# A change to a kernel

A Trainium2 kernel in raw Bass. Each change is traced through the code before it is run; then its result is given, and at the end why.

## The inputs

From the reference program:

~~~python
D_MODEL = 1024
BATCH = 1
SEQ = 256
DEPTH = 2
GRID_W = 64
CTX_LEN = 256
EPS = 1e-6
N_BRANCH = 4
BRANCH_W = 512
POOL_GROUPS = 4
POOL_GC = BRANCH_W // POOL_GROUPS
POOL_WINDOWS = (2, 4, 8, 16)
DIFF_HEADS = 4
DIFF_DH = 64
DIFF_DV = BRANCH_W // DIFF_HEADS
DIFF_QBLOCK = 128
ROPE_BASE = 10000.0
SGU_GROUPS = 4
SGU_GC = BRANCH_W // SGU_GROUPS
SGU_CHUNK = 128
NA_HEADS = 8
NA_DH = BRANCH_W // NA_HEADS
NA_WIN_R = 8
NA_WIN_C = 16
N_EXPERTS = 16
EC_CAPACITY = 2
D_EXPERT = 1024
COL_SIZES = (
    DIFF_HEADS * 2 * DIFF_DH,
    BRANCH_W,
    BRANCH_W,
    BRANCH_W,
    DIFF_HEADS * 2 * DIFF_DH,
    BRANCH_W,
    BRANCH_W,
    BRANCH_W,
    BRANCH_W,
    N_BRANCH * D_MODEL,
)
KV_COLS = sum(COL_SIZES[:4])
IN_COLS = sum(COL_SIZES)
kernel_name = "hybrid_gated_branch_dit_block"
_drawn_inputs = setup_inputs
def setup_inputs(seed: int = 0) -> dict:
    key = jax.random.key(seed)
    ks = jax.random.split(key, 24)
    nrm = lambda k, shape, s: jax.random.normal(k, shape, jnp.float32) * s
    D, L, E, F = D_MODEL, DEPTH, N_EXPERTS, D_EXPERT
    return {
        'x': nrm(ks[0], (BATCH, SEQ, D), 1.0),
        'c': nrm(ks[1], (BATCH, D), 1.0),
        'ctx': nrm(ks[2], (BATCH, CTX_LEN, D), 1.0),
        'c_ctx': nrm(ks[3], (D,), 1.0),
        'w_mod': nrm(ks[4], (L, D, 6 * D), 0.5 * D ** -0.5),
        'b_mod': nrm(ks[5], (L, 6 * D), 0.02),
        'norm1_g': 1.0 + nrm(ks[6], (L, D), 0.02),
        'norm2_g': 1.0 + nrm(ks[7], (L, D), 0.02),
        'w_in': nrm(ks[8], (L, D, IN_COLS), D ** -0.5),
        'pool_w': nrm(ks[9], (L, POOL_GROUPS, POOL_GC, POOL_GC), POOL_GC ** -0.5),
        'pool_scale': 1.0 + nrm(ks[10], (L, BRANCH_W), 0.1),
        'diff_lambda': nrm(ks[11], (L, 4, DIFF_DH), 0.1),
        'diff_subln_g': 1.0 + nrm(ks[12], (L, DIFF_DV), 0.02),
        'sgu_norm_g': 1.0 + nrm(ks[13], (L, BRANCH_W), 0.02),
        'sgu_w': nrm(ks[14], (L, SGU_GROUPS, SGU_CHUNK, SGU_CHUNK), SGU_CHUNK ** -0.5),
        'sgu_b': 1.0 + nrm(ks[15], (L, SGU_GROUPS, SGU_CHUNK), 0.1),
        'na_rpb': nrm(ks[16], (L, NA_HEADS, 2 * NA_WIN_R - 1, 2 * NA_WIN_C - 1), 0.1),
        'w_br': nrm(ks[17], (L, N_BRANCH, BRANCH_W, D), BRANCH_W ** -0.5),
        'w_out': nrm(ks[18], (L, D, D), D ** -0.5),
        'router_w': nrm(ks[19], (L, D, E), D ** -0.5),
        'moe_w1': nrm(ks[20], (L, E, D, F), D ** -0.5),
        'moe_w3': nrm(ks[21], (L, E, D, F), D ** -0.5),
        'moe_w2': nrm(ks[22], (L, E, F, D), F ** -0.5),
        'final_g': 1.0 + nrm(ks[23], (D,), 0.02),
    }
def setup_inputs(seed=0):
    import zlib
    import numpy as np
    out = dict(_drawn_inputs(seed))
    spreads = {}
    factors = {'norm1_g': 5.33,
     'norm2_g': 5.848,
     'diff_lambda': 3.451,
     'diff_subln_g': 8.0,
     'sgu_norm_g': 8.0,
     'sgu_b': 3.22,
     'na_rpb': 8.0,
     'final_g': 2.908}
    for name, (base, spread) in spreads.items():
        noise = np.random.default_rng([zlib.crc32(name.encode()), seed]).standard_normal(out[name].shape)
        drawn = base * np.exp(spread * noise) if base else spread * noise
        out[name] = __import__('jax').numpy.asarray(drawn.astype(out[name].dtype))
    for name, factor in factors.items():
        out[name] = (out[name] * factor).astype(out[name].dtype)
    return out
~~~

## The kernel

This version passes the check below. Parts that the changes do not touch are left out, as marked.

~~~python
import math
from contextlib import ExitStack
import numpy as np
import concourse.bass as bass
from concourse import mybir
D = 1024
T = 256
L = 2
GRID_W = 64
NBR = 4
E = 16
CAP = 2 * T // E
# ... lines 13 to 16 left out
KD = D // 128
MQ = 256
PQ = D // MQ
NEG = -1.0e30
NSLOT = 6
ESLOT = 12
EXTRA = NSLOT // 2
GROUPS = [("su", "f", 3584), ("sv", "t", 4096), ("pz", "f", 3072), ("dk", "f", 0), ("dv", "t", 512),
          ("nk", "f", 1024), ("nv", "t", 1536), ("dq", "f", 2048), ("nq", "f", 2560)]
KV = ("dk", "dv", "nk", "nv")
# ... lines 27 to 31 left out
MERGE_ORDER = (0, 2, 1, 3)
C_ID, C_FLIP, C_PERM = 0, 128, 256
# ... lines 34 to 41 stand in the diff
P_ALL = 1929
S_N1, S_N2, S_C, S_B = 0, 16, 32, 48
S_ALL = S_B + 4 * KD * L
def shape_constants():
    c = np.zeros((128, C_ALL), np.float32)
    p = np.arange(128)
    c[:, C_ID:C_ID + 128] = np.eye(128)
    c[:, C_FLIP:C_FLIP + 128] = np.eye(128)[::-1]
    c[p ^ 16, C_PERM + p] = 1.0
    nf = 16
    inv = (10000.0 ** (-np.arange(nf, dtype=np.float32) / nf)).astype(np.float32)
    t = np.arange(T)
    pos = np.stack([(t // GRID_W), (t % GRID_W)]).astype(np.float32)
    f = p % 64
    ang = pos[f // 32] * inv[f % 16][:, None]
    c[:, C_COS:C_COS + T] = np.cos(ang.astype(np.float32))
    c[:, C_SIN:C_SIN + T] = np.sin(ang.astype(np.float32)) * np.where(f % 32 < 16, -1.0, 1.0)[:, None]
    c[:, C_TRI:C_TRI + 128] = p[:, None] <= p[None, :]
    c[:, C_ONE:C_ONE + 128] = 1.0
    c[:, C_IOTA:C_IOTA + CAP] = 1.0 + np.arange(CAP)
    col = 63 - p % 64
    start = np.clip(col - NA_C // 2, 0, GRID_W - NA_C)
# ... lines 64 to 73 stand in the diff
        c[:, C_CNT + g * 16 + 8:C_CNT + g * 16 + 16] = 1.0 / n[-8:].astype(np.float32)
    return c
class Signal:
    def __init__(self, sem, per_layer):
        self.sem, self.per_layer = sem, per_layer
    def at(self, layer, count):
        return self.sem, sum(self.per_layer[:layer]) + count
def streams(l):
    return 2 if l < L - 1 else 1
# ... lines 83 to 89 left out
def w_units(l):
    units, later, nw, na, nt = [], [], 0, 0, 0
    for i, (name, kind, col) in enumerate(GROUPS):
        wide = name in KV or streams(l) == 2
        tiles = 4 if wide else 2
        for ch in range(4):
# ... lines 96 to 101 left out
                units.append(dict(kind="part", name=name, ch=ch, q=q, banks=[(nw + m) % 4 for m in range(tiles)]))
# ... lines 103 to 121 left out
    return u["kind"] == "w" or (u["kind"] == "part" and u["ch"] < 3) or (u["kind"] == "tile" and u["last"])
# ... lines 123 to 127 left out
def tr_units(l):
# ... lines 129 to 137 left out
                units.append(dict(kind="p", b=i - 1, a=1, by="dve", slot=i))
    for t, u in enumerate(units):
# ... lines 140 to 147 stand in the diff
    half, slots = NBR * KD // 2, attention_slots(l)
    steps = []
    for n in range(2 * half):
        u = dict(n=n, p=n // KD, v=n % KD, att=[], mod=[])
# ... lines 152 to 159 stand in the diff
    mods = [("mod", m) for m in u["mod"]]
    events = [("gates", 0)] + mods[:-1] + [("gates", 1)] + mods[-1:] + [("proj", None)]
    n, k, order = len(u["att"]), len(events), []
    for i, e in enumerate(events):
# ... lines 164 to 168 left out
def build(nc, A, out):
# ... lines 170 to 174 left out
    ctx = ExitStack()
    with ctx:
        def sb(name, shape, dt=f32, where=ctx):
            return where.enter_context(nc.sbuf_tensor(name, shape, dt))
        def signal(name, *per_layer):
            return Signal(ctx.enter_context(nc.semaphore(name)), list(per_layer))
        def counter(name):
            return ctx.enter_context(nc.semaphore(name))
        ring = sb("ring", [128, NSLOT, 1024])
        x = sb("x", [128, 4, D])
        with ExitStack() as rounded:
            arena_r = sb("arena_r", [128, 8, 2048], f32r, rounded)
            nab_r = sb("nab_r", [128, 8 * 6 * GRID_W], f32r, rounded)
        arena = sb("arena", [128, 8, 2048])
        nab_all = sb("nab", [128, 8 * 6 * GRID_W])
# ... lines 190 to 196 stand in the diff
        modp = sb("modp", [128, 2, MQ])
        modA = sb("modA", [128, 2, 2, KD])
        modB = sb("modB", [128, 2, 2, KD])
# ... lines 200 to 215 left out
        PS = ctx.enter_context(nc.psum_tensor("PS", [128, 8, 512], f32))
# ... lines 217 to 233 left out
        g1b = unit_of(6).rearrange("p (a b) -> p a b", a=2)
        htmp = unit_of(6).rearrange("p (a b) -> p a b", a=4)
        g2r = unit_of(7)[:, 0:D]
# ... lines 237 to 259 left out
        half = small[:, 12:16]
# ... lines 261 to 271 left out
        at = work[:, 4:6, :]
# ... lines 273 to 275 left out
        NT = [2 * streams(l) for l in range(L)]
# ... lines 277 to 280 left out
        extra_loaded = [counter(f"extra_loaded{i}") for i in range(EXTRA)]
        extra_used = counter("extra_used")
        consts_loaded = counter("consts_loaded")
# ... lines 284 to 304 stand in the diff
        xn_ready = signal("xn_ready", *NN)
        xt_ready = signal("xt_ready", 8, 8)
# ... lines 307 to 328 left out
        BL = [attention_blocks(l) for l in range(L)]
        NB = [len(b) for b in BL]
# ... lines 331 to 338 left out
        pv = signal("pv", *NB)
# ... lines 340 to 417 left out
        items, item_at = [], {}
        def item(kind, l, idx, release):
            item_at[kind, l, idx] = (len(items) % NSLOT, len(items) // NSLOT)
            items.append((kind, l, idx, release))
        def branch_items(n):
# ... lines 423 to 443 stand in the diff
                item("chunk", l, NW + NM + k, w_lo.at(l, NW + NM + k + 1))
        def mod_of(l, n):
            if l == 0:
                if n < MOD0:
                    return 0, n
                n -= MOD0
            first, second = mod_steps(l)
            return (first + second)[n]
        block = ctx.enter_context(nc.Block())
        def tr_banks(l):
            if l == 0:
                return [(s, kp) for s in range(2) for kp in range(4)]
            return [(s, kp) for kp in range(4) for s in range(2)]
        def mod_pairs(l):
# ... lines 458 to 464 stand in the diff
            return 2 * NT[l] - 4
# ... lines 466 to 474 left out
        def _(sync):
            w_mod_v = A["w_mod"].rearrange("l (k p) n -> l p k n", p=128)
# ... lines 477 to 481 left out
            def load_items(lo, hi):
                for n in range(lo, hi):
                    kind, l, idx, _ = items[n]
                    if n >= NSLOT:
# ... lines 486 to 495 stand in the diff
                        dst = dst[:, 0:512].rearrange("p (k n) -> p k n", k=4)
                    elif idx < NW:
                        _, form, c = GROUPS[idx // 4]
                        ch = idx % 4
                        if form == "f":
                            src = w_in_v[l, :, :, c + ch * 128:c + (ch + 1) * 128]
                            dst = dst.rearrange("p (k n) -> p k n", k=KD)
                        else:
                            src = w_in_v[l, :, 2 * ch:2 * ch + 2, c:c + 512]
                            dst = dst.rearrange("p (k n) -> p k n", k=2)
                    elif idx < NW + NM:
                        n_ = idx - NW
                        c = GATE_COL + MERGE_ORDER[n_ // KD] * D + (n_ % KD) * 128
                        src = w_in_v[l, :, :, c:c + 128]
                        dst = dst.rearrange("p (k n) -> p k n", k=KD)
# ... lines 511 to 519 stand in the diff
            at_item = 4
            for l in range(L):
                end = max(n for n, it in enumerate(items) if it[1] == l) + 1
                load_items(at_item, end)
                at_item = end
                G = GE[l]
                def load_pack(i, first):
                    n = 0
                    for w in experts:
                        for j in range(4):
                            for g in range(G):
                                src = w[l, ds(i * (G * 4) + (g * 4 + j), 1), :, :].rearrange("k p n -> p (k n)")
                                extra, s, turn = e_place(n, first)
                                if extra is not None:
                                    if extra == 0:
                                        for m in range(end - NSLOT, end):
                                            sync.wait_ge(*items[m][3])
# ... lines 537 to 547 left out
            sync.wait_ge(e_freed[1], L * (e_uses[1] + 1))
            sync.dma_start(fin_gain, A["final_g"]).then_inc(consts_loaded, 16)
            out_v = out.rearrange("o (m p) d -> p (o m) d", p=128)
            for m in range(2):
                sync.wait_ge(fin_act, m + 1)
                sync.wait_ge(fin_dve, m + 1)
                sync.dma_start(out_v[:, m, :], fin_out[:, m * D:(m + 1) * D]).then_inc(out_stored, 16)
            sync.wait_ge(out_stored, 32)
        @block.tensor
        def _(pe):
            def mm(o, a, b, first, last):
                return nc.tensor.matmul(o, a, b, start=first, stop=last)
            def take(key):
                slot, use = item_at[key]
                pe.wait_ge(loaded[slot], 16 * (use + 1))
                return ring[:, slot, :]
            def three(o, wh, wl, ah, al, first, last, weights_move):
                if weights_move:
                    mm(o, ah, wh, first, False)
                    mm(o, ah, wl, False, False)
                    return mm(o, al, wh, False, last)
# ... lines 569 to 625 stand in the diff
                    for kk in range(2):
                        for j in range(2):
                            k = 2 * kp + kk
# ... lines 629 to 644 stand in the diff
                tok = NS * T
                transposes(l, tr_banks(l)[4 if l == 0 else 0:])
# ... lines 647 to 653 left out
                    if u["kind"] == "tile":
# ... lines 655 to 776 left out
                done = MOD0 if l == 0 else 0
                for u in MERGE[l]:
                    n, j, v = u["n"], NW + u["n"], u["v"]
                    for what, arg in unit_events(u):
# ... lines 781 to 807 left out
                            i.then_inc(projs.sem, 1)
# ... lines 809 to 819 stand in the diff
                    pe.sem_inc(e_freed[s], 1)
                def output(k, m):
                    j = NW + NM + k
                    for n in range(2):
# ... lines 824 to 830 left out
                        elif k < KD - 2 and m == NT[l] - 1 and n == 1:
                            i.then_inc(chunk_sum.sem, 1)
# ... lines 833 to 840 stand in the diff
                pe.wait_ge(*m_lo.at(l, KD - 1))
# ... lines 842 to 909 left out
                G, R = GE[l], CAP * NS
                W = G * CAP
# ... lines 912 to 1005 left out
                combine(NP[l] - 1)
# ... lines 1007 to 1013 stand in the diff
            def high(l, j):
# ... lines 1015 to 1020 left out
                nc.scalar.activation(wr[:, j % 2, 0, :], ring[:, slot, :], ACT.Copy).then_inc(w_hi.sem, 1)
# ... lines 1022 to 1031 left out
            def modulate(l):
                act.wait_ge(*mod_ready.at(*MODULATED[l]))
                pairs = mod_pairs(l)
                def part_high(t):
# ... lines 1036 to 1039 left out
                    s, kp, _ = pairs[t]
# ... lines 1041 to 1043 left out
                for t in range(0, len(pairs), 2):
                    s, kp, turned = pairs[t]
# ... lines 1046 to 1060 left out
            for l in range(L):
                NS = streams(l)
# ... lines 1063 to 1084 left out
                    if u["kind"] == "tile":
# ... lines 1086 to 1102 left out
                def attention(i_):
                    for u in tr:
                        if u["slot"] == i_ and u["kind"] == "o":
                            _, s, qt, _ = blocks[4 * u["g"]]
                            act.wait_ge(*tr_made.at(l, u["t"] + 1))
                            act.wait_ge(*lam_ready.at(l, 1))
                            nc.scalar.activation(region["dq"][:, :, s * T + qt * 128:s * T + (qt + 1) * 128],
                                                 PS[:, 2 + u["t"] % 2, :].rearrange("p (a b) -> p a b", a=4),
                                                 ACT.Copy, scale=subg).then_inc(at_act.sem, 1)
# ... lines 1112 to 1123 left out
                    for u in tr:
                        if u["slot"] == i_ and u["by"] == "act" and u["kind"] == "p":
# ... lines 1126 to 1129 left out
                            if readers:
                                act.wait_ge(*pv.at(l, readers[-1] + 1))
                            nc.scalar.activation(at[:, u["t"] % 2, 0:nkt * 128], PS[:, 2 + u["t"] % 2, 0:nkt * 128],
                                                 ACT.Copy).then_inc(at_act.sem, 1)
                    g = (i_ - 5) // 4
                    if (i_ - 5) % 4 == 0 and 0 <= g < NG[l] and blocks[4 * g][0] == "diff":
                        act.wait_ge(*pv.at(l, 4 * g + 4))
# ... lines 1137 to 1139 left out
                    elif (i_ - 5) % 4 == 0 and 0 <= g < NG[l]:
                        _, s, qt, _ = blocks[4 * g]
                        act.wait_ge(*pv.at(l, 4 * g + 4))
# ... lines 1143 to 1158 stand in the diff
                    act.wait_ge(*at_act.at(l, tr_n["act"]))
                    act.wait_ge(*o_norm.at(l, NG[l]))
                    nc.scalar.activation(br_hi_of[b][:, k, 0:tok], branches[:, b, k, 0:tok], ACT.Copy)\
                        .then_inc(branch_hi.sem, 1)
                def projection_high(n):
# ... lines 1164 to 1169 left out
                    nc.scalar.activation(wbr[:, n % 2, 0, :], ring[:, slot, 0:512], ACT.Copy).then_inc(wbr_hi.sem, 1)
                for u in MERGE[l]:
# ... lines 1172 to 1185 left out
                            high(l, NW + n + 2)
                    if n >= HALF:
# ... lines 1188 to 1199 stand in the diff
                if l == 0:
                    act.wait_ge(*m_lo.at(l, KD))
                    act.dma_start(x[:, 0:2, :], A["x"].rearrange("o (m p) d -> p (o m) d", p=128)).then_inc(x_back, 16)
                    act.dma_start(x[:, 2:4, :], A["ctx"].rearrange("o (m p) d -> p (o m) d", p=128)).then_inc(x_back, 16)
                for k in range(2, KD):
                    high(l, NW + NM + k)
                def turned_copy(m):
                    act.wait_ge(*turned_x.at(l, 2 * m + 1))
                    nc.scalar.activation(xT[:, m, 0:512], PS[:, 2 * m, :], ACT.Copy).then_inc(turned_act.sem, 1)
                for m in range(NT[l]):
# ... lines 1210 to 1212 left out
                    if m == max(1, NT[l] - 2):
                        act.wait_ge(*shift_logits.at(l, 1))
                        rows = 32 * NT[l]
# ... lines 1216 to 1218 left out
                nc.scalar.activation(rconst[:, 0:NT[l], :], PS[:, 0, 0:rows].rearrange("p (m e) -> p m e", e=2 * E),
                                     ACT.Copy).then_inc(shift_copied.sem, 1)
# ... lines 1221 to 1260 left out
        def _(pool):
# ... lines 1262 to 1267 left out
            def load_bias(l):
                for h in range(8):
                    for r in range(2):
                        start = ((l * 8 + h) * RPB_R + (RPB_R // 2 - 3)) * RPB_C + RPB_C * r + RPB_C // 2 - 63
                        src = bass.AP(tensor=rpb_v.tensor, offset=rpb_v.offset + start,
# ... lines 1273 to 1275 left out
            def inverse_root(sq, mean, root, n, scale, ready):
                step(pool.tensor_scalar(mean[:, 0:n], sq, scale, EPS, ALU.mult, ALU.add))
                pool.tensor_tensor(root[:, 0:n], mean[:, 0:n], half[:, 0:n], ALU.pow).then_inc(ready, 1)
            def norm_roots(nn, n_streams):
                for s in range(n_streams):
                    pool.wait_ge(*sq_done.at(nn, 2 * s + 2))
                    c = slice(2 * s, 2 * s + 2)
                    inverse_root(ss[:, c], ms[:, c], rstd[:, c], 2, 1.0 / D, rstd_done.sem)
            pool.memset(cond[:, :, :], 0.0).then_inc(cond_ready, 1)
            pool.memset(half, -0.5).then_inc(half_ready, 1)
            pool.memset(rwm[:, :, KD * E:], 0.0).then_inc(half_ready, 1)
            pool.wait_ge(half_ready, 2)
            for l in range(L):
                NS = streams(l)
                tok = NS * T
# ... lines 1291 to 1296 stand in the diff
                load_bias(l)
                pool.wait_ge(*v_stats.at(l, 1))
                inverse_root(vmv[:, 0:2 * NS, 1], vms, vrstd, 2 * NS, 1.0, v_rstd.sem)
# ... lines 1300 to 1306 stand in the diff
                for g, w in enumerate(POOL_W):
                    z = region["pz"][:, g, 0:tok].rearrange("p (s t) -> p s t", s=NS)
# ... lines 1309 to 1327 left out
                pool.tensor_tensor(tb, tb, cst[:, C_MASK:C_MASK + GRID_W].unsqueeze(1).broadcast_to([128, 48, GRID_W]),
                                   ALU.add).then_inc(bias_masked.sem, 1)
# ... lines 1330 to 1332 left out
                for c in range(pool_adds(l)):
# ... lines 1334 to 1336 left out
                    pool.tensor_tensor(xs_, xs_, mix_tmp(c), ALU.add).then_inc(mix_x.sem, 1)
                norm_roots(2 * l + 1, NS)
            for m in range(2):
                pool.wait_ge(*sq_done.at(4, m + 1))
                inverse_root(ss[:, m:m + 1], ms[:, m:m + 1], rstd[:, m:m + 1], 1, 1.0 / D, rstd_done.sem)
        @block.vector
        def _(dve):
# ... lines 1344 to 1348 left out
            def low(l, j):
                if j >= NC_ALL:
                    return
                slot, _ = item_at["chunk", l, j]
                dve.wait_ge(*w_hi.at(l, j + 1))
# ... lines 1354 to 1361 stand in the diff
                g0 = (S_N1 if norm == 0 else S_N2) + KD * ml
                shift, scale = (stay[:, b:b + KD].unsqueeze(1).broadcast_to([128, 2, KD])
                                for b in (S_B + KD * (4 * ml + 2 * norm), S_B + KD * (4 * ml + 2 * norm + 1)))
# ... lines 1365 to 1368 left out
                nc.vector.tensor_tensor(modB[:, norm, :, :], cols[:, 0, :, :], shift, ALU.add).then_inc(mod_ready.sem, 1)
            def normalise(nn, s):
                dve.wait_ge(*rstd_done.at(nn, s + 1))
                for m in range(2 * s, 2 * s + 2):
                    nc.vector.tensor_scalar(xn[:, m, :], x[:, m, :], rstd[:, m:m + 1], None, ALU.mult)\
                        .then_inc(xn_ready.sem, 1)
            def modulate(l):
                dve.wait_ge(*mod_ready.at(*MODULATED[l]))
                pairs = mod_pairs(l)
                def part_low(t):
                    s, kp, _ = pairs[t]
# ... lines 1380 to 1384 left out
                for t in range(1, len(pairs), 2):
                    s, kp, turned = pairs[t]
                    dve.wait_ge(*xt_ready.at(l, turned + 1))
                    if t >= 4:
                        dve.wait_ge(*h_lo.at(l, t - 3))
                    for kk in range(2):
                        k = 2 * kp + kk
                        ins = nc.vector.tensor_scalar(htmp[:, t % 4, kk * T:(kk + 1) * T],
                                                      PS[:, 4 * s + kp, kk * T:(kk + 1) * T],
                                                      modA[:, 0, s, k:k + 1], modB[:, 0, s, k:k + 1],
                                                      ALU.mult, ALU.add)
                    ins.then_inc(tmp_dve.sem, 1)
                    if t > 1:
# ... lines 1398 to 1410 stand in the diff
                tok = NS * T
                lam_init = 0.8 - 0.6 * math.exp(-0.3 * l)
# ... lines 1413 to 1431 left out
                for u in units:
# ... lines 1433 to 1435 left out
                    if u.get("by") == "dve":
                        bank = PS[:, u["bank"], :]
                        if u["kind"] == "rope":
                            dve.wait_ge(*aux_sum.at(l, n_aux))
                            two = region[u["name"]][:, 2 * u["pair"]:2 * u["pair"] + 2, 0:T]
                            turned = work[:, 4, :].rearrange("p (a b) -> p a b", a=2)
# ... lines 1442 to 1459 left out
                            if u["kind"] == "tile":
# ... lines 1461 to 1566 left out
                for u in MERGE[l]:
# ... lines 1568 to 1573 left out
                    for (what, arg), after in zip(events, events[1:] + [(None, None)]):
# ... lines 1575 to 1578 left out
                        elif what == "proj":
# ... lines 1580 to 1584 left out
                            first = u["p"] == 0
                            dst = mT[l][:, v, :] if first else sgt[:, n % 2, 0:tok]
# ... lines 1587 to 1590 left out
                            if first:
                                dve.sem_inc(merged.sem, 1)
                            else:
# ... lines 1594 to 1605 stand in the diff
                        projection_low(n + 1)
# ... lines 1607 to 1613 left out
                rw = par[:, P_RW:P_RW + KD * E].rearrange("p (k e) -> p k e", k=KD)
                for s in range(NS):
# ... lines 1616 to 1622 stand in the diff
                    dve.wait_ge(*turned_x.at(l, 2 * m + h + 1))
                    nc.vector.tensor_copy(xT[:, m, h * 512:(h + 1) * 512], PS[:, 2 * m + h, :])\
                        .then_inc(turned_dve.sem, 1)
                def residual(c):
# ... lines 1627 to 1629 left out
                    nc.vector.tensor_tensor(xs_, xs_, mix_tmp(c), ALU.add).then_inc(mix_x.sem, 1)
# ... lines 1631 to 1642 left out
                rows = 32 * NT[l]
                dve.wait_ge(*logitsT.at(l, 1))
                nc.vector.tensor_copy(lgT[0:rows, :], PS[0:rows, logits_bank(l), 0:128]).then_inc(logitsT_copied.sem, 1)
# ... lines 1646 to 1652 left out
                nc.vector.tensor_tensor(lg, lg, rconst[:, 0:NT[l], 0:E], ALU.add).then_inc(logits_ready.sem, 1)
# ... lines 1654 to 1662 left out
                RE = NS * E
# ... lines 1664 to 1720 left out
                def pack(i, first, last):
# ... lines 1722 to 1743 left out
                    for h in range(2):
                        nc.vector.tensor_tensor(ysb[:, h * 512:(h + 1) * 512], PS[:, 4 + h, :],
                                                g2r[:, h * 512:(h + 1) * 512], ALU.mult).then_inc(y_ready.sem, 1)
                G = GE[l]
# ... lines 1748 to 1752 left out
                    pack(i, False, False)
# ... lines 1754 to 1760 stand in the diff
                dve.wait_ge(*rstd_done.at(4, m + 1))
                nc.vector.scalar_tensor_tensor(out=fin_out[:, m * D + 512:(m + 1) * D], in0=x[:, m, 512:1024],
                                               scalar=rstd[:, m:m + 1], in1=fin_gain[:, 512:1024], op0=ALU.mult,
                                               op1=ALU.mult).then_inc(fin_dve, 1)
def layout(inputs):
# ... lines 1766 to 1768 left out
    wide = lambda v: np.broadcast_to(v.reshape(1, -1), (128, v.size))
    par = np.zeros((L, 128, P_ALL), np.float32)
    stay = np.zeros((128, S_ALL), np.float32)
    for l in range(L):
# ... lines 1773 to 1780 left out
        stay[:, S_N1 + KD * l:S_N1 + KD * (l + 1)] = cols(a["norm1_g"][l], KD)
        stay[:, S_N2 + KD * l:S_N2 + KD * (l + 1)] = pairs(a["norm2_g"][l])
        for n, part in enumerate((0, 1, 3, 4)):
# ... lines 1784 to 1793 stand in the diff
    from concourse.bass_utils import run_bass_kernel_spmd
# ... lines 1795 to 1802 left out
~~~

## The check

Each version is built for the chip and then run in the instruction-level simulator with its race detector on. The run must end, and the outputs must be finite and agree with the reference within bounds. A version can fail by a data race, a semaphore race, a deadlock, NaN or inf, wrong values, a read of memory that it has not written, or a refusal by the build. The simulator fills memory that was never written with NaN and refuses most reads of bytes that still belong to an earlier tile.

## Change 1, to the kernel above

~~~diff
--- before.py
+++ after.py
@@ -34,8 +34,8 @@
 C_COS, C_SIN = 384, 640
 C_TRI, C_ONE = 896, 1024
 C_IOTA, C_MASK = 1152, 1184
-C_SELC, C_SELR, C_SELY = 1248, 1250, 1506
-C_CNT = 1634
+C_SELC = 1248
+C_CNT = 1256
 C_ALL = C_CNT + 4 * 16
 P_POOLW, P_SGUW, P_RW, P_SGUB, P_LAM = 0, 512, 1024, 1152, 1664
 P_PSC, P_SUBG, P_SGUG = 1920, 1924, 1925
@@ -64,10 +64,9 @@
     k = np.arange(GRID_W)
     inside = (k[None, :] >= start[:, None]) & (k[None, :] < start[:, None] + NA_C)
     c[:, C_MASK:C_MASK + GRID_W] = np.where(inside, 0.0, NEG)
-    for s in range(2):
-        c[p % 32 == s, C_SELC + s] = 1.0
-        c[p % 32 == s, C_SELR + 128 * s:C_SELR + 128 * s + 128] = 1.0
-        c[:, C_SELY:C_SELY + 128] += ((p % 32 == s)[:, None] & ((p // CAP) % 2 == s)[None, :])
+    for j in range(4):
+        for s in range(2):
+            c[32 * j + s, C_SELC + 2 * j + s] = 1.0
     for g, w in enumerate(POOL_W):
         n = np.clip(t + w // 2, 0, T) - np.clip(t - w // 2, 0, T)
         c[:, C_CNT + g * 16:C_CNT + g * 16 + 8] = 1.0 / n[:8].astype(np.float32)
@@ -140,8 +139,8 @@
         u["t"] = t
     return by_engine(units)
 def mod_steps(l):
-    first = [(l, q) for q in range(3 * PQ, 5 * PQ)] + ([(l + 1, q) for q in range(2 * PQ)] if l + 1 < L else [])
-    second = [(l, q) for q in range(2 * PQ, 3 * PQ)] + [(l, q) for q in range(5 * PQ, 6 * PQ)]
+    first = [(l, 3), (l, 4)] + ([(l + 1, 0), (l + 1, 1)] if l + 1 < L else [])
+    second = [(l, 2), (l, 5)]
     return first, second
 def merge_steps(l):
     first, second = mod_steps(l)
@@ -152,8 +151,8 @@
         if n < half:
             u["att"] = list(range(n * slots // half, (n + 1) * slots // half))
         todo, start, at_ = (first, 0, n) if n < half else (second, len(first), n - half)
-        u["mod"] = [(start + t // 2, t % 2)
-                    for t in range(at_ * 2 * len(todo) // half, (at_ + 1) * 2 * len(todo) // half)]
+        u["mod"] = [(start + t // KD, t % KD)
+                    for t in range(at_ * KD * len(todo) // half, (at_ + 1) * KD * len(todo) // half)]
         steps.append(u)
     return steps
 def unit_events(u):
@@ -190,7 +189,7 @@
         cst = sb("cst", [128, C_ALL])
         par = sb("par", [128, P_ALL])
         stay = sb("stay", [128, S_ALL])
-        bm = sb("bm", [6 * PQ, L, MQ])
+        bm = sb("bm", [128, 2, MQ])
         work = sb("work", [128, 9, 512])
         small = sb("small", [128, 256])
         cond = sb("cond", [128, KD, 32])
@@ -284,21 +283,20 @@
         x_loaded = counter("x_loaded")
         par_loaded = counter("par_loaded")
         bias_loaded = counter("bias_loaded")
+        gate_bias_loaded = counter("gate_bias_loaded")
         bias_masked = signal("bias_masked", 1, 1)
         half_ready = counter("half_ready")
         cond_ready = counter("cond_ready")
-        MOD0 = 2 * PQ
+        MOD0 = 2
         MODS = [len(mod_steps(l)[0]) + len(mod_steps(l)[1]) for l in range(L)]
         MS = [MOD0 + MODS[0], MODS[1]]
-        mod_half = signal("mod_half", *MS)
-        mod_sum = signal("mod_sum", *MS)
+        mod_step = signal("mod_step", *[KD * n for n in MS])
         mod_part = signal("mod_part", *MS)
         mod_cols = signal("mod_cols", 3, 1)
         mod_ready = signal("mod_ready", 3, 1)
         MODULATED = [(0, 1), (0, 3), (0, 2), (1, 1)]
-        NGB = [PQ * streams(l) + PQ for l in range(L)]
-        gate_bc = signal("gate_bc", *NGB)
-        gate_rows = signal("gate_rows", *NGB)
+        NGD = [16 * PQ * streams(l) + 16 * (16 if streams(l) == 2 else PQ) for l in range(L)]
+        gate_loaded = signal("gate_loaded", *NGD)
         NN = [2 * n for _, _, n in norms]
         sq_done = signal("sq_done", *NN)
         rstd_done = signal("rstd_done", *[n for _, _, n in norms[:4]], 2)
@@ -423,21 +421,21 @@
             if n < HALF - 1:
                 return [n]
             return [n, n + 1] if n == HALF - 1 else [m for m in (n + 1,) if m < NM]
-        def mod_item(l, n, half_):
-            item("mod", l, 2 * n + half_, (mod_sum if half_ else mod_half).at(l, n + 1))
+        def mod_item(l, n, k):
+            item("mod", l, KD * n + k, mod_step.at(l, KD * n + k + 1))
         for n in range(MOD0):
-            mod_item(0, n, 0)
-            mod_item(0, n, 1)
+            for k in range(KD):
+                mod_item(0, n, k)
         for l in range(L):
             for q in range(NW + 2):
                 item("chunk", l, q, w_lo.at(l, q + 1))
             done = MOD0 if l == 0 else 0
             for u in MERGE[l]:
-                for m_, half_ in u["mod"][:-1]:
-                    mod_item(l, done + m_, half_)
+                for m_, k in u["mod"][:-1]:
+                    mod_item(l, done + m_, k)
                 item("chunk", l, NW + u["n"] + 2, w_lo.at(l, NW + u["n"] + 3))
-                for m_, half_ in u["mod"][-1:]:
-                    mod_item(l, done + m_, half_)
+                for m_, k in u["mod"][-1:]:
+                    mod_item(l, done + m_, k)
                 for n in branch_items(u["n"]):
                     item("br", l, n, projs.at(l, n + 1) if n < HALF else wbr_lo.at(l, n - HALF + 1))
             for k in range(2, KD):
@@ -458,7 +456,7 @@
             order = tr_banks(l)
             return [(s, kp, order.index((s, kp))) for kp in range(4) for s in range(2)]
         def mod_bank(l, n):
-            return 5 + n % 2 if l == 0 and n < MOD0 else 7
+            return 5 + n if l == 0 and n < MOD0 else 7
         def logits_bank(l):
             return 2 if NT[l] == 4 else 4
         def pool_adds(l):
@@ -486,10 +484,8 @@
                         sync.wait_ge(*items[n - NSLOT][3])
                     dst = ring[:, n % NSLOT, :]
                     if kind == "mod":
-                        ml, q = mod_of(l, idx // 2)
-                        k0 = idx % 2 * (KD // 2)
-                        src = w_mod_v[ml, :, k0:k0 + KD // 2, q * MQ:(q + 1) * MQ]
-                        dst = dst.rearrange("p (k n) -> p k n", k=KD // 2)
+                        ml, part = mod_of(l, idx // KD)
+                        src = w_mod_v[ml, :, idx % KD, part * D:(part + 1) * D]
                     elif kind == "br":
                         p, v = idx // KD, idx % KD
                         src = w_br_v[l, MERGE_ORDER[p], :, :, v * 128:(v + 1) * 128]
@@ -511,9 +507,31 @@
                     else:
                         src = w_out_v[l, idx - NW - NM]
                     sync.dma_start(dst, src).then_inc(loaded[n % NSLOT], 16)
+                    if n in gate_after:
+                        spread_gates(*gate_after[n])
+            def spread_gates(l, n):
+                ml, part = mod_of(l, n)
+                sync.wait_ge(*mod_part.at(l, n + 1))
+                sync.wait_ge(*pv.at(l, NB[l]))
+                for j in range(PQ):
+                    c = slice(j * MQ, (j + 1) * MQ)
+                    def row(s, copies):
+                        return modp[32 * j + s:32 * j + s + 1, n % 2, :].unsqueeze(1).broadcast_to([1, copies, MQ])
+                    if part == 2:
+                        for s in range(streams(ml)):
+                            sync.dma_start(g1b[:, s, c], row(s, 128)).then_inc(gate_loaded.sem, 16)
+                    elif streams(ml) == 1:
+                        sync.dma_start(g2r[:, c], row(0, 128)).then_inc(gate_loaded.sem, 16)
+                    else:
+                        for b in range(4):
+                            sync.dma_start(g2r[CAP * b:CAP * (b + 1), c], row(b % 2, CAP)).then_inc(gate_loaded.sem, 16)
+            gate_after = {}
+            for n, (kind, l, idx, _) in enumerate(items):
+                if kind == "mod" and idx % KD == KD - 1 and mod_of(l, idx // KD)[1] % 3 == 2:
+                    end = max(m for m, it in enumerate(items) if it[1] == l)
+                    gate_after[min(n + NSLOT + 1, end)] = (l, idx // KD)
             sync.dma_start(stay[:, :], A["stay"]).then_inc(consts_loaded, 16)
             sync.dma_start(cst[:, :], A["cst"]).then_inc(consts_loaded, 16)
-            sync.dma_start(bm[:, :, :], A["b_mod"].rearrange("l (a b) -> a l b", b=MQ)).then_inc(consts_loaded, 16)
             load_items(0, 4)
             sync.dma_start(x[:, 0:2, :], A["x"].rearrange("o (m p) d -> p (o m) d", p=128)).then_inc(x_loaded, 16)
             sync.dma_start(x[:, 2:4, :], A["ctx"].rearrange("o (m p) d -> p (o m) d", p=128)).then_inc(x_loaded, 16)
@@ -569,57 +587,34 @@
                 mm(o, wh, ah, first, False)
                 mm(o, wh, al, False, False)
                 return mm(o, wl, ah, False, last)
-            bc = [0, 0]
             def mod_post(l, n):
-                ml, q = mod_of(l, n)
-                part, ch = q // PQ, q % PQ
+                part = mod_of(l, n)[1]
+                if part % 3 == 2:
+                    return
                 pe.wait_ge(*mod_part.at(l, n + 1))
-                if part % 3 == 2:
-                    for s in range(streams(ml) if part == 2 else 1):
-                        if bc[l] >= 2:
-                            pe.wait_ge(*gate_rows.at(l, bc[l] - 1))
-                        if part == 5 and streams(ml) == 2:
-                            pick = cst[:, C_SELY:C_SELY + 128]
-                        else:
-                            pick = cst[:, C_SELR + 128 * s:C_SELR + 128 * s + 128]
-                        mm(PS[:, bc[l] % 2, 0:MQ], pick, modp[:, n % 2, :], True, True).then_inc(gate_bc.sem, 1)
-                        bc[l] += 1
-                else:
-                    for c in range(MQ // 128):
-                        col = 256 + 32 * (part // 3) + 2 * ((part % 3) * KD + ch * (MQ // 128) + c)
-                        half_row = modp[:, n % 2, c::2] if part > 2 else modp[:, n % 2, c * 128:(c + 1) * 128]
-                        i = mm(PS[:, 7, col:col + 2], half_row,
-                               cst[:, C_SELC:C_SELC + 2], True, True)
-                    if part % 3 == 1 and ch == PQ - 1:
-                        i.then_inc(mod_cols.sem, 1)
-            def mod_chunk(l, n, half_):
-                ml, q = mod_of(l, n)
-                w = take(("mod", l, 2 * n + half_))
+                col = 256 + 32 * (part // 3) + 16 * (part % 3)
+                turned = PS[:, 7, col:col + 16].rearrange("p (j c s) -> p c j s", j=PQ, c=2)
+                for c in range(2):
+                    half_row = modp[:, n % 2, c::2] if part > 2 else modp[:, n % 2, c * 128:(c + 1) * 128]
+                    i = mm(turned[:, c, :, :], half_row, cst[:, C_SELC:C_SELC + 8], True, True)
+                if part % 3 == 1:
+                    i.then_inc(mod_cols.sem, 1)
+            def mod_chunk(l, n, k):
+                w = take(("mod", l, KD * n + k))
                 start = l == 0 and n < MOD0
-                if half_ == 0:
-                    if start and n >= 2:
-                        pe.wait_ge(*mod_part.at(l, n - 1))
-                    elif n and not start:
+                if k == 0:
+                    if n and not start:
                         pe.wait_ge(*mod_part.at(l, n))
                     if l == 0 and n == MOD0:
                         pe.wait_ge(*mod_ready.at(0, 1))
                     if n == (MOD0 if l == 0 else 0) + len(mod_steps(l)[0]):
                         pe.wait_ge(*mod_ready.at(l, 3 if l == 0 else 1))
                 o = PS[:, mod_bank(l, n), 0:MQ]
-                rows = q // PQ % 3 == 2
-                for j in range(4):
-                    i = nc.tensor.matmul(o[32 * j:32 * j + 32, :], cond[:, 4 * half_ + j, :], w[:, j * MQ:(j + 1) * MQ],
-                                         start=(half_ == 0), stop=(half_ == 1 and (j > 0 or not rows)),
+                for j in range(PQ):
+                    i = nc.tensor.matmul(o[32 * j:32 * j + 32, :], cond[:, k, :], w[:, j * MQ:(j + 1) * MQ],
+                                         start=(k == 0), stop=(k == KD - 1),
                                          tile_position=(0, 32 * j), skip_group_check=True)
-                if half_ == 0:
-                    i.then_inc(mod_half.sem, 1)
-                    return
-                if not rows:
-                    i.then_inc(mod_sum.sem, 1)
-                    return
-                nc.tensor.matmul(o[0:2, :], cst[0:6 * PQ, C_ID + q:C_ID + q + 1].broadcast_to([6 * PQ, 2]), bm[:, ml, :],
-                                 start=False, stop=True, tile_position=(0, 0), skip_group_check=True)\
-                    .then_inc(mod_sum.sem, 1)
+                i.then_inc(mod_step.sem, 1)
             def transposes(l, banks):
                 for s, kp in banks:
                     pe.wait_ge(*xn_ready.at(2 * l, 2 * s + 2))
@@ -629,16 +624,17 @@
                             i = nc.tensor.transpose(PS[:, 4 * s + kp, kk * T + j * 128:kk * T + (j + 1) * 128],
                                                     xn[:, 2 * s + j, k * 128:(k + 1) * 128], ident)
                     i.then_inc(xt_ready.sem, 1)
-            pe.wait_ge(consts_loaded, 48)
+            pe.wait_ge(consts_loaded, 32)
             pe.wait_ge(cond_ready, 2)
-            for n in range(MOD0):
-                mod_chunk(0, n, 0)
-                mod_chunk(0, n, 1)
-                if n:
-                    mod_post(0, n - 1)
-                if n == MOD0 - 2:
-                    transposes(0, tr_banks(0)[0:4])
-            mod_post(0, MOD0 - 1)
+            for k in range(KD):
+                mod_chunk(0, 0, k)
+            for k in range(KD - 2):
+                mod_chunk(0, 1, k)
+            mod_post(0, 0)
+            transposes(0, tr_banks(0)[0:4])
+            for k in range(KD - 2, KD):
+                mod_chunk(0, 1, k)
+            mod_post(0, 1)
             pe.wait_ge(*mod_ready.at(0, 1))
             for l in range(L):
                 NS = streams(l)
@@ -809,11 +805,10 @@
                         elif what == "att":
                             attention(arg)
                         else:
-                            m_, half_ = arg
-                            if half_ == 0 and m_:
+                            m_, k = arg
+                            if k == 0 and m_:
                                 mod_post(l, done + m_ - 1)
-                            mod_chunk(l, done + m_, half_)
-                mod_post(l, done + MODS[l] - 1)
+                            mod_chunk(l, done + m_, k)
                 pe.wait_ge(*projs.at(l, NM))
                 pe.wait_ge(*pv.at(l, nb))
                 for s in range(7):
@@ -833,8 +828,6 @@
                 for k in range(KD - 2):
                     pe.wait_ge(*w_lo.at(l, NW + NM + k + 1))
                     pe.wait_ge(*m_lo.at(l, k + 1))
-                    if k == 0:
-                        pe.wait_ge(*gate_rows.at(l, NGB[l]))
                     for m in range(NT[l]):
                         output(k, m)
                 pe.wait_ge(*w_lo.at(l, NW + NM + KD - 1))
@@ -1007,7 +1000,7 @@
                 pe.wait_ge(*comb_x.at(l, 2 * NT[l] * NP[l]))
         @block.scalar
         def _(act):
-            act.wait_ge(consts_loaded, 48)
+            act.wait_ge(consts_loaded, 32)
             act.wait_ge(cond_ready, 1)
             nc.scalar.activation(cond[:, :, 0:2], stay[:, S_C:S_C + 16].rearrange("p (s k) -> p k s", s=2),
                                  ACT.Silu).then_inc(cond_ready, 1)
@@ -1143,16 +1136,6 @@
                         nc.scalar.activation(region["nq"][:, :, s * T + qt * 128:s * T + (qt + 1) * 128],
                                              PS[:, 4, :].rearrange("p (a b) -> p a b", a=4)[:, :, ::-1], ACT.Copy)\
                             .then_inc(o_norm.sem, 1)
-                bc = [0]
-                done = MOD0 if l == 0 else 0
-                def gate_rows_of(m_):
-                    ml, q = mod_of(l, done + m_)
-                    part, c = q // PQ, slice(q % PQ * MQ, (q % PQ + 1) * MQ)
-                    for s in range(streams(ml) if part == 2 else 1):
-                        act.wait_ge(*gate_bc.at(l, bc[0] + 1))
-                        nc.scalar.activation(g1b[:, s, c] if part == 2 else g2r[:, c], PS[:, bc[0] % 2, 0:MQ], ACT.Copy)\
-                            .then_inc(gate_rows.sem, 1)
-                        bc[0] += 1
                 def branch_high(t):
                     b, k = MERGE_ORDER[2 + t // 4], t % 4
                     act.wait_ge(*pv.at(l, nb))
@@ -1188,12 +1171,7 @@
                         projection_high(n + 1)
                     if HALF <= n < HALF + 4:
                         branch_high(4 + n - HALF)
-                    for m_, half_ in u["mod"]:
-                        if half_ == 0 and m_ > len(mod_steps(l)[0]):
-                            gate_rows_of(m_ - 1)
                 for k in range(KD):
-                    if k == KD - 1:
-                        gate_rows_of(MODS[l] - 1)
                     act.wait_ge(*merged.at(l, NM - KD + k + 1))
                     act.wait_ge(*chunk_sum.at(l, NW + NM))
                     nc.scalar.activation(hTr[:, 0, k, 0:tok], mT[l][:, k, :], ACT.Copy, scale=0.5).then_inc(m_hi.sem, 1)
@@ -1291,6 +1269,7 @@
                 if l:
                     pool.wait_ge(*logits.at(l - 1, 1))
                 pool.dma_start(par[:, :], A["par"][l]).then_inc(par_loaded, 16)
+                pool.dma_start(bm[:, :, :], A["gate_bias"][l]).then_inc(gate_bias_loaded, 16)
                 norm_roots(2 * l, 2)
                 if l == 0:
                     pool.wait_ge(*mod_ready.at(0, 1))
@@ -1300,7 +1279,7 @@
                 n = last_of(WU[l][0], "pz", "w")
                 pool.wait_ge(*w_act.at(l, n["act"]))
                 pool.wait_ge(*w_dve.at(l, n["dve"]))
-                pool.wait_ge(consts_loaded, 48)
+                pool.wait_ge(consts_loaded, 32)
                 PW = T + 16
                 za, zb = (work[:, 2 * i_:2 * i_ + 2, :].rearrange("p a b -> p (a b)")[:, 0:2 * PW].rearrange(
                     "p (s t) -> p s t", s=2) for i_ in (0, 1))
@@ -1354,8 +1333,14 @@
                 nc.vector.tensor_tensor(wr[:, j % 2, 1, :], ring[:, slot, :], wr[:, j % 2, 0, :].bitcast(f32),
                                         ALU.subtract).then_inc(w_lo.sem, 1)
             def mod_out(l, n):
-                dve.wait_ge(*mod_sum.at(l, n + 1))
-                nc.vector.tensor_copy(modp[:, n % 2, :], PS[:, mod_bank(l, n), 0:MQ]).then_inc(mod_part.sem, 1)
+                part = mod_of(l, n)[1]
+                dve.wait_ge(*mod_step.at(l, KD * (n + 1)))
+                if part % 3 < 2:
+                    nc.vector.tensor_copy(modp[:, n % 2, :], PS[:, mod_bank(l, n), 0:MQ]).then_inc(mod_part.sem, 1)
+                    return
+                dve.wait_ge(gate_bias_loaded, 16 * (l + 1))
+                nc.vector.tensor_tensor(modp[:, n % 2, :], PS[:, mod_bank(l, n), 0:MQ], bm[:, part // 3, :], ALU.add)\
+                    .then_inc(mod_part.sem, 1)
             def mod_columns(l, ml, norm, sec):
                 dve.wait_ge(*mod_cols.at(l, sec))
                 cols = PS[:, 7, 256 + 32 * norm:288 + 32 * norm].rearrange("p (a k s) -> p a s k", a=2, s=2)
@@ -1398,13 +1383,12 @@
                         part_low(t - 2)
                     part_low(t - 1)
                 part_low(len(pairs) - 1)
-            dve.wait_ge(consts_loaded, 48)
-            for n in range(MOD0):
-                mod_out(0, n)
-                if n == MOD0 - 3:
-                    dve.wait_ge(x_loaded, 32)
-                    normalise(0, 0)
-                    normalise(0, 1)
+            dve.wait_ge(consts_loaded, 32)
+            dve.wait_ge(x_loaded, 32)
+            mod_out(0, 0)
+            normalise(0, 0)
+            normalise(0, 1)
+            mod_out(0, 1)
             mod_columns(0, 0, 0, 1)
             for l in range(L):
                 NS = streams(l)
@@ -1594,12 +1578,12 @@
                                 nc.vector.tensor_tensor(mT[l][:, v, :], mT[l][:, v, :], dst, ALU.add)\
                                     .then_inc(merged.sem, 1)
                         elif what == "mod":
-                            m_, half_ = arg
-                            if half_ == 0 and m_ == len(mod_steps(l)[0]):
+                            m_, k = arg
+                            if k == 0 and m_ == len(mod_steps(l)[0]):
                                 mod_columns(l, l, 1, 3 if l == 0 else 1)
                                 if l + 1 < L:
                                     mod_columns(l, l + 1, 0, 3)
-                            if half_ == 1:
+                            if k == KD - 1:
                                 mod_out(l, done + m_)
                     low(l, NW + n + 2)
                     if n >= HALF:
@@ -1616,7 +1600,7 @@
                     ins = nc.vector.tensor_tensor(rwm[:, s, 0:KD * E].rearrange("p (k e) -> p k e", k=KD), rw, modA[:, 1, s, :].unsqueeze(2).broadcast_to([128, KD, E]),
                                                   ALU.mult)
                 ins.then_inc(rw_scaled.sem, 1)
-                dve.wait_ge(*gate_rows.at(l, NGB[l]))
+                dve.wait_ge(*gate_loaded.at(l, NGD[l]))
                 if l == 0:
                     dve.wait_ge(x_back, 32)
                 def turned_copy(m, h):
@@ -1754,7 +1738,7 @@
                 pack(NP[l] - 1, False, True)
                 add_combined(NP[l] - 1)
                 dve.wait_ge(*comb_x.at(l, 2 * NT[l] * NP[l]))
-            dve.wait_ge(consts_loaded, 64)
+            dve.wait_ge(consts_loaded, 48)
             for m in range(2):
                 nc.vector.tensor_tensor(fin_out[:, m * D:m * D + 512], x[:, m, 0:512], fin_gain[:, 0:512], ALU.mult)\
                     .then_inc(fin_scaled, 1)
@@ -1784,10 +1768,15 @@
             b = S_B + KD * (4 * l + n)
             v = a["b_mod"][l, part * D:(part + 1) * D]
             stay[:, b:b + KD] = pairs(v) if part > 2 else cols(v, KD)
+    gate_bias = np.zeros((L, 128, 2, MQ), np.float32)
+    for n, part in enumerate((2, 5)):
+        v = a["b_mod"][:, part * D:(part + 1) * D].reshape(L, PQ, MQ)
+        for s in range(2):
+            gate_bias[:, s::32, n, :] = v
     stay[:, S_C:S_C + KD] = cols(a["c"][0], KD)
     stay[:, S_C + KD:S_C + 2 * KD] = cols(a["c_ctx"], KD)
-    d = {n: a[n] for n in ("x", "ctx", "w_mod", "b_mod", "w_in", "w_br", "w_out", "na_rpb", "moe_w1", "moe_w3", "moe_w2")}
-    d.update(par=par, stay=stay, cst=shape_constants(), final_g=np.ascontiguousarray(wide(a["final_g"])))
+    d = {n: a[n] for n in ("x", "ctx", "w_mod", "w_in", "w_br", "w_out", "na_rpb", "moe_w1", "moe_w3", "moe_w2")}
+    d.update(par=par, stay=stay, cst=shape_constants(), gate_bias=gate_bias, final_g=np.ascontiguousarray(wide(a["final_g"])))
     return d
 def kernel(**inputs):
     import concourse.bacc as bacc
~~~

### Trace

1. The diff in order.
- Constants: `C_SELR`, `C_SELY` go; `C_SELC` is 8 columns at 1248, `C_CNT` is 1256.
- `mod_steps`/`merge_steps`: a unit is one 1024-column part, with `KD`=8 chunks.
- `bm` becomes [128, 2, 256], loaded per layer by Pool from `gate_bias` (`gate_bias_loaded`).
- Semaphores: `mod_step`, `gate_loaded` replace `mod_half`, `mod_sum`, `gate_bc`, `gate_rows`; `MOD0`=2.
- Ring items: `mod_item(l, n, k)`; source is `w_mod_v[ml, :, k, part]`.
- Sync: `spread_gates` broadcasts `modp` rows into `g1b`/`g2r` by DMA.
- PE: `mod_post`, `mod_chunk`, prelude order; the trailing `mod_post` and the `gate_rows` wait go.
- ACT: `gate_rows_of` goes. DVE: `mod_out`, prelude, `gate_loaded` wait. Constant waits are 32 and 48. `layout` adds `gate_bias`.

2. Steps and items. Layer 0: n=0,1 are parts 0,1; n=2..5 are (0,3),(0,4),(1,0),(1,1); n=6,7 are (0,2),(0,5). With half=16 the first half runs 8*4/16=2 chunks per step: step 0 has (0,0),(0,1), step 15 has (3,6),(3,7). The second half runs 1 per step: step 16 has (4,0), step 31 has (5,7). Layer 1 runs 1 and 1. Items follow the split `[:-1]`, chunk, `[-1:]`, which matches `unit_events`. `MS` is 8 and 4, so `mod_step` counts 64 and 32. Closed.

3. Arithmetic. Chunk k puts `cond[:, k, :]` against `w[:, j*256:...]` into quadrant j of the bank, start at k=0, stop at k=7. Does a start in quadrant 1 erase quadrant 0? The Trainium skill's PSUM page limits the cleared region to the bank times the quadrants written, and each j writes one quadrant. Row 32j+s then holds stream s, columns 256j..256j+255; the other rows come from zeroed `cond` columns, so they are finite. `mod_post` with selector column 2j+s writes col+4j+2c+s = col+2(2j+c)+s, and `mod_columns` reads "(a k s)" with k=2j+c. Parts 3 and 4 take `c::2`, which keeps the old pair ordering. Values agree.

4. Bank 7 shares sums (0:256) and turned columns (256:320). Does `mod_post`'s start clear an open sum? It runs only at `k == 0 and m_`, before the next part opens and after `mod_part` of the previous part. In the prelude the sums are in banks 5 and 6, `mod_post(0,0)` writes bank 7, and the transposes write banks 0..3. No open group is hit.

5. Waits on bank 7 readers. For (0,2), PE waits `mod_part.at(0,2)` and `mod_ready.at(0,1)`. At n=6, `mod_post(0,5)` raises `mod_cols` to 3 (part 1, part 4, part 1 of layer 1); DVE at arg (4,0) runs two `mod_columns` with sec 3 and `mod_ready` reaches 3, which PE awaits. At n=7, `mod_post(0,6)` returns without a wait, but `mod_chunk` waits `mod_part.at(0,7)`. Layer 1 at n=2: `mod_cols.at(1,1)` comes from `mod_post(1,1)`, and `mod_ready.at(1,1)` follows. No cycle.

6. The removed PE waits. The last `mod_out` reads bank 7 at step 31, and the output phase with NT=4 evidently uses banks 2m+n up to 7. Can PE overwrite bank 7 before that read? `output` waits `m_lo.at(l, 1)`. `m_lo` is not in Pool's printed code and ACT waits on it, so it belongs to DVE. Its input `m_hi` is made by ACT after the MERGE loop. The DVE line is left out; after `for u in MERGE[l]` it would follow `mod_out` in DVE order. Banks 0 and 1 no longer have gate readers.

7. `modp` reuse. The gate rows of layer 0 are n=6 and 7, slots 0 and 1. The next `mod_out` calls to write them are `mod_out(1,0)` and `mod_out(1,1)`, behind DVE's `gate_loaded.at(0, NGD[0])`. In layer 1, n=2,3 overwrite slots read by `mod_post(1,0)` and `mod_post(1,1)`, both ahead of the `mod_step` that DVE awaits. Closed.

8. Gate counts. Layer 0: part 2 issues 4*2=8 DMAs (128), part 5 issues 4*4=16 (256), total 384 = 16*4*2+16*16. Layer 1: 4+4 DMAs = 128 = 16*4+16*4. Only full totals are waited on, so the skill's warning about several DMAs sharing a semaphore does not bite. Layer 1's DMAs need `mod_part.at(1,3)`, which DVE makes after passing 384. No different increment can meet the wait.

9. Placement of `spread_gates`. The last mod item of step 31 is followed by chunks k=2..7, six items, so min(n+7, end) = n+6 = end; the part 2 gate is far earlier, so keys differ. Does sync block while an earlier item is needed? At item n+6 or n+7 everything through n is loaded, and `mod_part` needs only events up to item n's. `pv.at(l, NB[l])` is met, since attention events lie in the first half. `gate_after` is filled before `load_items(0, 4)`. No deadlock.

10. `g1b` shares `unit_of(6)` with `htmp`, and the DMA replaces an ACT writer. DVE's `htmp` work precedes `mod_part` in DVE order; ACT's feeds PE through h, and PE's later `mod_step` precedes `mod_part`. Attention readers in PE are covered by `pv`. Other uses of units 6 and 7 are in left-out lines. DVE's `gate_loaded` wait stands where `gate_rows` stood, before the residuals.

11. Operand legality. The DMA source is partition 32j+s, then step 0 count 128, then 256 contiguous: partitions come from dim 0 alone, and a source may repeat. The source is [1,128,256] and the destination [128,256]; element counts agree (32,768). Likewise the matmul output is [128,4,2] against 8 moving columns. The Trainium skill does not say that ranks must match, so some build risk stays. `mod_out` for gates has one PSUM input and one SBUF input, legal on VectorE.

12. `bm`. Pool loads it behind `logits.at(l-1, 1)`, after DVE's layer 0 reads, and DVE waits 16*(l+1). `gate_bias[:, s::32, n, :]` takes (L,4,256) for rows 32j+s, and `bm[:, part//3]` selects 0 or 1. Gate steps always have ml = l. Space: `bm` stays 2048 bytes, `cst` shrinks.

13. Prelude. Sync issues items 0..3, then x. PE does 8+6 chunks, `mod_post(0,0)` on `mod_part` 1, transposes on `xn_ready`, and the final 2. DVE does `mod_out(0,0)`, normalises, `mod_out(0,1)`. `x_loaded` depends on nothing in PE. `consts_loaded` totals 32 early and 48 with `fin_gain`, matching the waits.

14. Weighing. Counts, banks and buffer turns all close. The riskiest new access is the broadcast DMA from `modp` into `g1b`/`g2r`, closed by `sync.wait_ge(*mod_part.at(l, n + 1))` before and `dve.wait_ge(*gate_loaded.at(l, NGD[l]))` after. What remains is a builder objection to mismatched ranks, or an unseen ACT or Pool user of units 6 and 7. The forecast is a pass.

Verdict before the run: it passes the check (chance of passing: 81 in 100).

### Result

The version passed the check. It also gave the right result on a Trainium2 chip.

## Why change 1 passed

A near version deadlocked:

~~~text
DeadlockException: Deadlock detected!
simulate(): machine quiescent with 50 timeline(s) still parked — deadlock:
  core 0 I-10713: parked on SemWait { wait: SyncWait { sync_type: semaphore, id: 196, ant_name: Some("mix_gated"), wait_mode: sem_ge_imm, wait_value: Some(1), wait_reg: None }, receive_overhead_ns: 35 }
  core 0 I-11822: parked on SemWait { wait: SyncWait { sync_type: semaphore, id: 146, ant_name: Some("gate_loaded"), wait_mode: sem_ge_imm, wait_value: Some(384), wait_reg: None }, receive_overhead_ns: 11 }
[cut]
~~~

From that version to this one:

~~~diff
--- before.py
+++ after.py
@@ -508,6 +508,6 @@
                         src = w_out_v[l, idx - NW - NM]
                     sync.dma_start(dst, src).then_inc(loaded[n % NSLOT], 16)
-                    if n - NSLOT - 1 in gate_ends:
-                        spread_gates(*gate_ends[n - NSLOT - 1])
+                    if n in gate_after:
+                        spread_gates(*gate_after[n])
             def spread_gates(l, n):
                 ml, part = mod_of(l, n)
@@ -526,8 +526,9 @@
                         for b in range(4):
                             sync.dma_start(g2r[CAP * b:CAP * (b + 1), c], row(b % 2, CAP)).then_inc(gate_loaded.sem, 16)
-            gate_ends = {}
+            gate_after = {}
             for n, (kind, l, idx, _) in enumerate(items):
                 if kind == "mod" and idx % KD == KD - 1 and mod_of(l, idx // KD)[1] % 3 == 2:
-                    gate_ends[n] = (l, idx // KD)
+                    end = max(m for m, it in enumerate(items) if it[1] == l)
+                    gate_after[min(n + NSLOT + 1, end)] = (l, idx // KD)
             sync.dma_start(stay[:, :], A["stay"]).then_inc(consts_loaded, 16)
             sync.dma_start(cst[:, :], A["cst"]).then_inc(consts_loaded, 16)
~~~

The weakest point is where the sync queue issues the part 5 gate DMAs of layer 0. At step 31 the last mod item n is (5,7). After it come only the chunks of `for k in range(2, KD)`, six items, so n+6 is the layer's last item and n+`NSLOT`+1 = n+7 belongs to layer 1. `load_items` for layer 1 comes in the next trip of the sync loop, behind layer 0's expert packs.

The near version tested `n - NSLOT - 1 in gate_ends`, so it spread part 5 only when item n+7 was loaded. Part 2 gives 8 DMAs (128) and part 5 gives 16 (256). The count stayed at 128 at most, and DVE's `dve.wait_ge(*gate_loaded.at(l, NGD[l]))` needs 384, the `wait_value` in the message. The residual work behind it never ran; the parked `mix_gated` wait for 1 is likely its consequence. Sync then likely parks inside the packs, at a wait the cut message does not show.

`gate_after[min(n + NSLOT + 1, end)]` moves the spread to n+6, inside layer 0. The same cap serves layer 1, which has no later items. Rule, from the code: the producer of a count must be issued before its queue reaches work that needs that count.

The trace in hindsight. The forecast was right. Step 9 decided it: six items follow, so min(n+7, end) = n+6 = end. Step 8's 384 is the value in the near version's message. Step 6 rests on left-out lines: the place of `m_lo` in DVE order and the banks of `output` were inferred. Step 10 leaves other users of units 6 and 7 unseen. Step 14 ranks the broadcast DMA as riskiest, while the near version broke on the issue position that step 9 closed. The build and the chip run settle step 11's doubt over mismatched ranks. The race-checked pass settles steps 6 and 10 for the simulator only; the chip run gave right values.

To carry over. When DMAs are hung on a later item of a software-prefetched load stream, count the items left in that layer after the trigger, and check that the DMAs are issued before the queue enters work that depends on their semaphore.
